# A change to a kernel

A Trainium2 kernel in raw Bass. Each change is traced through the code before it is run; then its result is given, and at the end why.

## The inputs

From the reference program:

~~~python
D_MODEL = 2048
BATCH = 1
SEQ = 256
DEPTH = 2
DEC_BATCH = 1
DEC_SEQ = 32
PAST_LEN = 256
CHUNK = 64
N_MIXERS = 2
N_LRU_LAYERS = (DEPTH + 1) // 2
N_POOL_LAYERS = DEPTH // 2
D_RNN = D_MODEL
LRU_HEADS = 8
LRU_BLOCK = D_RNN // LRU_HEADS
CONV_WIDTH = 4
LRU_C = 8.0
POOL_WINDOWS = (2, 4, 8, 16)
POOL_GROUPS = 4
POOL_GROUP_DIM = D_MODEL // POOL_GROUPS
POOL_STATE = max(POOL_WINDOWS) - 1
MOE_GROUPS = 4
MOE_EXPERTS_PER_GROUP = 4
N_EXPERTS = MOE_GROUPS * MOE_EXPERTS_PER_GROUP
MOE_TOP_K = 2
D_EXPERT = 512
DEEPNORM_ALPHA = (2.0 * DEPTH) ** 0.25
DEEPNORM_BETA = (8.0 * DEPTH) ** -0.25
LN_EPS = 1e-5
kernel_name = "hawk_pool_hmoe_stream_step"
F32 = jnp.float32
~~~

The reference program's inputs, by name, type and shape:

~~~text
x_prompt: float32 [1, 256, 2048]
x_sample: float32 [1, 32, 2048]
state_lru_h: float32 [1, 1, 2048]
state_lru_conv: float32 [1, 1, 3, 2048]
state_pool: float32 [1, 1, 15, 2048]
lru_w_in: float32 [1, 2048, 4096]
lru_conv_w: float32 [1, 4, 2048]
lru_conv_b: float32 [1, 2048]
lru_w_a: float32 [1, 8, 256, 256]
lru_b_a: float32 [1, 8, 256]
lru_w_x: float32 [1, 8, 256, 256]
lru_b_x: float32 [1, 8, 256]
lru_lambda: float32 [1, 2048]
lru_w_out: float32 [1, 2048, 2048]
pool_w: float32 [1, 4, 512, 512]
pool_scale: float32 [1, 2048]
ln_g: float32 [2, 2, 2048]
ln_b: float32 [2, 2, 2048]
moe_router_g_w: float32 [2, 2048, 4]
moe_router_g_b: float32 [2, 4]
moe_router_e_w: float32 [2, 2048, 16]
moe_router_e_b: float32 [2, 16]
moe_w_gate_up: float32 [2, 16, 2048, 1024]
moe_w_down: float32 [2, 16, 512, 2048]
~~~

## The kernel

This version passes the check below. Parts that the changes do not touch are left out, as marked.

~~~python
import numpy as np
import concourse.bass as bass
from concourse import mybir
from contextlib import ExitStack
F32 = mybir.dt.float32
F32R = mybir.dt.float32r
I32 = mybir.dt.int32
ALU = mybir.AluOpType
ACT = mybir.ActivationFunctionType
AX = mybir.AxisListType
D = 2048
KD = D // 128
TP, TS = 256, 32
T = TP + TS
TILES = [(0, 128), (128, 128), (256, 32)]
HEADS = 8
CW = 4
TG = TP + TS + CW - 1
SEAM = TP + CW - 2
UX = TG + CW - 1
NG, NE = 4, 4
FE = 512
KF = FE // 128
W = 96
MORE = T // (W + 1)
PW = 15
PT = TS + PW
ALPHA = 4.0 ** 0.25
EPS = 1e-5
NSLOT, SLOT = 6, 4096
SLOT0 = 4
C_OUT = 3 * HEADS
N_OUT = 8
C_MOE0 = C_OUT + N_OUT
PER_WIN = 24
DN_WIN = 8
C_POOL = C_MOE0 + NG * PER_WIN
C_MOE1 = C_POOL + NG
DONE_MOE0 = C_MOE0
DONE_POOL = DONE_MOE0 + NG * DN_WIN
DONE_MOE1 = DONE_POOL + NG
NPART, PART = 4, 512
PARTS_CHUNK = SLOT // PART
PARTS_GU = 4 * PARTS_CHUNK
PARTS_WIN = NE * PARTS_GU
WINDOW_ORDER = [("gu", 0), ("gu", 1), ("dn", 0), ("gu", 2), ("dn", 1), ("gu", 3), ("dn", 2), ("dn", 3)]
KINDS = [kind for kind, e in WINDOW_ORDER for _ in range(4 if kind == "gu" else 2)]
WINDOW_POS = {we: sum(4 if k == "gu" else 2 for k, _ in WINDOW_ORDER[:i]) for i, we in enumerate(WINDOW_ORDER)}
V_CW, V_CB, V_BA, V_BX, V_LAM, V_LNG, V_LNB, V_SCALE, V_H0, V_CONV0 = 0, 4, 5, 6, 7, 8, 12, 16, 17, 18
def slot_of(n):
    return (n + SLOT0) % NSLOT
def dmas_of(n):
    return 2 if n < C_OUT and n % 3 == 2 else 1
def ready_at(n):
    return 16 * sum(dmas_of(m) for m in range(n % NSLOT, n + 1, NSLOT))
LRU_LINKS = 28
MOE_LINKS = 5
CREDIT = 16
class SelfOrder:
    def __init__(self, eng, sem):
        self.eng, self.sem, self.n, self.i, self.per = eng, sem, 0, None, 0
    def start(self, i, per):
        self.i, self.per, self.n = i, per, 0
    def __call__(self, ins):
        self.n += 1
        ins.then_inc(self.sem, 1)
        self.eng.wait_ge(self.sem, self.n if self.i is None else self.i * self.per + self.n)
    def check(self):
        assert self.n == self.per, (self.n, self.per)
def encoder_step(nc, A, O):
    ctx = ExitStack()
    with ctx:
        def sb(name, shape, dt=F32):
            return ctx.enter_context(nc.sbuf_tensor(name, shape, dt))
        def sem(name):
            return ctx.enter_context(nc.semaphore(name))
        ring = sb("ring", [128, NSLOT, SLOT])
        xT = sb("xT", [128, KD, T])
        z = xT
        xtok = sb("xtok", [128, 3, D])
        arena = sb("arena", [128, 4096])
        prmT = sb("prmT", [128, 24 * KD])
        wrT = sb("wrT", [128, 2, 20, KD])
        brow = sb("brow", [1, 2, 20])
# ... lines 85 to 87 left out
        before = sb("before", [128, 128])
# ... lines 89 to 99 left out
        tiny = sb("tiny", [128, 1])
        mark = sb("mark", [1, 32])
        uext = sb("uext", [128, 2, UX])
        sq = sb("sq", [128, 2, T])
        mean = sb("mean", [128, T])
        rstd = sb("rstd", [128, T])
        nmr = sb("nmr", [128, T])
# ... lines 107 to 124 left out
        ps = ctx.enter_context(nc.psum_tensor("ps", [128, 8, 512], F32))
        def carve(tensor, at, *shape):
            n = int(np.prod(shape))
            v = tensor[:, at:at + n]
            names = " ".join("abc"[:len(shape)])
            kw = {"abc"[i]: s for i, s in enumerate(shape[1:], 1)}
            return v.rearrange(f"p ({names}) -> p {names}", **kw) if len(shape) > 1 else v
        whi = sb("whi", [128, NPART, PART], F32R)
        wlo = sb("wlo", [128, NPART, PART], F32R)
        xhi = sb("xhi", [128, KD, W], F32R)
        xlo = sb("xlo", [128, KD, W], F32R)
        osb = carve(arena, 0, D)
        act = [carve(arena, 2048 + 384 * i, KF, W) for i in range(2)]
        th = carve(arena, 2816, FE)
        P = carve(arena, 3328, 3, W)
        S = carve(arena, 3616, T)
        gslot = carve(arena, 3904, NE)
        prow = carve(sq[:, :, :].rearrange("p a t -> p (a t)"), 0, 3, 128)
        xTf = xT[:, :, :].rearrange("p k t -> p (k t)")
        wbase = [arena, xTf]
        wrow = [(b[0:16, 0:512].rearrange("k (p g) -> k p g", g=4),
                 b[0:16, 512:2560].rearrange("k (p g) -> k p g", g=16)) for b in wbase]
        pstrow = arena[0:120, 2560:2816].rearrange("r (a p) -> r a p", a=2)
        prow_out = arena[0:PT, 0:D]
        UC, GG, GS, TR, TX, AA, TL = [carve(arena, i * 2 * TG, 2, TG) for i in range(7)]
        xtf = xtok[:, :, :].rearrange("p i d -> p (i d)")
        yT = carve(xtf, 0, KD, T)
        PX = PW + TP + PW + TS
# ... lines 153 to 157 left out
        ring_ready = [sem(f"ring_ready{i}") for i in range(NSLOT)]
        chunks_done = sem("chunks_done")
        hi_ready, lo_ready, parts_used = sem("hi_ready"), sem("lo_ready"), sem("parts_used")
# ... lines 161 to 184 left out
        two = range(2)
# ... lines 186 to 192 left out
        aux_full = [sem(f"aux_full{i}") for i in two]
        aux_act = [sem(f"aux_act{i}") for i in two]
        aux_dve = [sem(f"aux_dve{i}") for i in two]
        th_ready = [sem(f"th_ready{i}") for i in two]
        gated = [sem(f"gated{i}") for i in two]
        xhi_ready = [sem(f"xhi_ready{i}") for i in two]
        o_act = [sem(f"o_act{i}") for i in two]
        o_dve = [sem(f"o_dve{i}") for i in two]
        vmoe = [sem(f"vmoe{i}") for i in two]
# ... lines 202 to 212 left out
        def ring_at(n):
            return ring[:, slot_of(n), :]
        block = ctx.enter_context(nc.Block())
        @block.sync
        def _(eng):
# ... lines 218 to 221 left out
            def lru_head(h, hh, it):
                for j in range(3):
# ... lines 224 to 233 left out
                    else:
# ... lines 235 to 237 left out
                        for a, w in enumerate((w_a, w_x)):
                            src = w[bass.ds(h * (256 * 256), 256 * 256)]\
                                .rearrange("(k p j) -> p k j", k=2, p=128)
                            eng.dma_start(dst[:, a * 512:(a + 1) * 512].rearrange("p (k j) -> p k j", k=2), src)\
                               .then_inc(ring_ready[slot_of(n)], 16)
            for hh in range(2):
                lru_head(hh, hh, None)
# ... lines 245 to 248 left out
            for i in range(N_OUT):
                n = C_OUT + i
                eng.wait_ge(chunks_done, n - NSLOT + 1)
                eng.dma_start(ring_at(n).rearrange("p (k c) -> p k c", c=256), w_out[:, :, i * 256:(i + 1) * 256])\
                   .then_inc(ring_ready[slot_of(n)], 16)
            def window_loads(l, group, seq, base, first=False):
                def snap(v):
                    return v if isinstance(v, int) else eng.snap(v)
                n = base
                done = DONE_MOE0 if l == 0 else DONE_MOE1
                for kind, e in WINDOW_ORDER:
                    for c in range(4 if kind == "gu" else 2):
                        w, per_expert, k = (gu_w[l], D * 2 * FE, 4) if kind == "gu" else (dn_w[l], FE * D, 2)
                        at = snap(group * (NE * per_expert) + (e * per_expert + c * 128 * SLOT))
                        p = n - base
                        last = (p - NSLOT) % PER_WIN
                        before_w = 0 if p >= NSLOT else 1
                        upto = KINDS[:last + 1]
                        dn_need = snap(seq * DN_WIN + (done + upto.count("dn") - before_w * DN_WIN))
                        lo_need = snap(seq * PARTS_WIN + (l * NG * PARTS_WIN + CREDIT + PARTS_CHUNK *
                                           (upto.count("gu") - before_w * KINDS.count("gu"))))
                        if first and before_w:
                            eng.wait_ge(chunks_done, snap(seq * DN_WIN + (done - NSLOT + 1 + p)))
                        elif KINDS[last] == "dn":
                            eng.wait_ge(chunks_done, dn_need)
                        else:
                            eng.wait_ge(lo_ready, lo_need)
                        src = w[bass.ds(at, 128 * SLOT)].rearrange("(k p f) -> p k f", k=k, p=128)
                        dst = ring_at(n).rearrange("p (k f) -> p k f", k=k)
                        eng.dma_start(dst, src).then_inc(ring_ready[slot_of(n)], 16)
                        n += 1
            extra = 0
            for l, base in enumerate((C_MOE0, C_MOE1)):
                if l == 1:
                    for g in range(NG):
                        n = C_POOL + g
                        if g < 2:
                            lo_need = eng.snap(extra * PARTS_WIN + (CREDIT + NG * PARTS_WIN - (1 - g) * PARTS_CHUNK))
                            eng.wait_ge(lo_ready, lo_need)
                        else:
                            need = eng.snap(extra * DN_WIN + (DONE_POOL - 4 + (g - 1)))
                            eng.wait_ge(chunks_done, need)
                        eng.dma_start(ring_at(n)[:, 0:2048].rearrange("p (k j) -> p k j", k=4), pool_w[g])\
                           .then_inc(ring_ready[slot_of(n)], 16)
                window_loads(l, 0, extra, base, first=True)
                with eng.Fori(1, NG) as w:
# ... lines 295 to 328 left out
        def _(eng):
# ... lines 330 to 337 left out
            def rows(v, src):
                r0, q = (v % 8) * KD, v // 8
                eng.dma_start(prow[r0:r0 + src.shape[0], q, :], src).then_inc(prm_in, 16)
# ... lines 341 to 414 left out
            def layer_norm(n, vec):
                for k in range(KD):
                    if n in (0, 2):
                        eng.wait_ge(z_ready[n], k + 1)
                    elif k == 0:
                        eng.wait_ge(zall[n], 1)
                    if k >= 2:
                        eng.wait_ge(sq_used[n], k - 1)
                    eng.activation(sq[:, k % 2, :], z[:, k, :], ACT.Square).then_inc(sq_ready[n], 1)
                eng.wait_ge(var_ready[n], 1)
                eng.activation(rstd[:, :], rstd[:, :], ACT.Sqrt).then_inc(std_ready[n], 1)
                for k in range(KD):
                    if k % 4 == 0:
                        eng.wait_ge(norm_q[n], k // 4 + 1)
                    g, b = (V_LNG + vec) * KD + k, (V_LNB + vec) * KD + k
                    eng.activation(xT[:, k, :], z[:, k, :], ACT.Identity, scale=prmT[:, g:g + 1],
                                   bias=prmT[:, b:b + 1]).then_inc(x_ready[n], 1)
            def moe(l):
# ... lines 433 to 438 left out
                if l == 0:
                    eng.wait_ge(cstT_full, 1)
                    eng.activation(cstT[:, :], ps[:, 2, 0:128], ACT.Copy).then_inc(cstT_ready, 1)
                    eng.wait_ge(cstT_ready, 1)
                    dst = [O["lru_conv_prompt"][0, 0, k] for k in range(3)] + [O["lru_conv_sample"][0, 0, k] for k in range(3)]
# ... lines 444 to 446 left out
                eng.wait_ge(route_ready[l], 1)
                n_win = eng.value_load(route_i[0:1, l, 0:1], min_val=NG, max_val=NG + MORE)
                base = C_MOE0 if l == 0 else C_MOE1
                done = DONE_MOE0 if l == 0 else DONE_MOE1
                with eng.Fori(0, n_win) as w:
                    seq = w if l == 0 else w + act_extra[0]
                    def high_parts(e, part):
                        n0 = base + WINDOW_POS["gu", e]
                        for q in part:
                            n, at = n0 + q // PARTS_CHUNK, q % PARTS_CHUNK
                            if at == 0:
                                eng.wait_ge(ring_ready[slot_of(n)], seq * 64 + ready_at(n))
                            eng.wait_ge(parts_used, seq * PARTS_WIN + ((l * NG + 0) * PARTS_WIN + e * PARTS_GU + q + 1))
                            eng.activation(whi[:, q % NPART, :], ring_at(n)[:, at * PART:(at + 1) * PART], ACT.Copy)\
                               .then_inc(hi_ready, 1)
                    def transposed(e):
                        eng.wait_ge(aux_full[l], w * 26 + (7 + e))
                        eng.activation(act[e % 2][:, :, :].rearrange("p f w -> p (f w)"), ps[:, 6 + e % 2, 0:KF * W],
                                       ACT.Copy).then_inc(aux_act[l], 1)
                    high_parts(0, range(NPART))
                    eng.wait_ge(aux_full[l], w * 26 + 1)
                    eng.activation(S[0:W, :], ps[0:W, 6, 0:T], ACT.Copy).then_inc(aux_act[l], 1)
                    eng.wait_ge(aux_full[l], w * 26 + 2)
                    eng.activation(gslot[0:W, :], ps[0:W, 7, 0:NE], ACT.Copy, scale=0.5).then_inc(aux_act[l], 1)
                    for q in range(4):
                        eng.wait_ge(aux_full[l], w * 26 + (3 + q))
                        eng.activation(xhi[:, 4 * q:4 * q + 4, :],
                                       ps[:, 6 + q % 2, 0:4 * W].rearrange("p (k w) -> p k w", k=4), ACT.Copy)\
                           .then_inc(xhi_ready[l], 1)
                    for e in range(NE):
                        high_parts(e, range(NPART if e == 0 else 0, PARTS_GU))
                        if e >= 1:
                            transposed(e - 1)
                        eng.wait_ge(parts_used, seq * PARTS_WIN + (l * NG * PARTS_WIN + NPART + (e + 1) * PARTS_GU))
                        eng.activation(th[0:W, :], ps[0:W, 0, :], ACT.Tanh, scale=0.5).then_inc(th_ready[l], 1)
                    transposed(3)
                    eng.wait_ge(chunks_done, seq * DN_WIN + (done + DN_WIN))
                    for b in range(2):
                        last = eng.activation(osb[0:W, b * 512:(b + 1) * 512], ps[0:W, 2 + b, :], ACT.Copy)
                    last.then_inc(o_act[l], 1)
                if l == 0:
                    act_extra.append(eng.snap(n_win - NG))
# ... lines 489 to 506 left out
        def _(eng):
# ... lines 508 to 585 left out
            def layer_norm(n):
                for k in range(KD):
                    eng.wait_ge(sq_ready[n], k + 1)
                    mm(ps[:, 6, 0:T], onesd[:, :], sq[:, k % 2, :], start=(k == 0), stop=(k == KD - 1))\
                        .then_inc(sq_used[n], 1)
                eng.wait_ge(zsum_ready[n], 1)
                mm(ps[:, 7, 0:T], onesd[:, :], zsum[:, :], start=True, stop=True).then_inc(stat_done[n], 1)
            def moe(l):
# ... lines 594 to 620 left out
                n_win = eng.value_load(route_i[0:1, l, 0:1], min_val=NG, max_val=NG + MORE)
                with eng.Fori(0, n_win) as w:
                    seq = w if l == 0 else w + pe_extra[0]
                    def gate_up(e, chunks):
                        if chunks[0] == 0:
                            eng.wait_ge(gated[l], w * 4 + (e + 1))
                        for c in chunks:
                            if e == 0:
                                eng.wait_ge(aux_dve[l], w * 20 + (3 + c))
                            for q in range(c * PARTS_CHUNK, (c + 1) * PARTS_CHUNK):
                                k, half, buf = q // 2, q % 2, q % NPART
                                eng.wait_ge(lo_ready, seq * PARTS_WIN + (l * NG * PARTS_WIN + CREDIT + e * PARTS_GU + q + 1))
                                o = ps[0:W, half, :]
                                mm(o, xhi[:, k, :], whi[:, buf, :], start=(k == 0), stop=False)
                                mm(o, xlo[:, k, :], whi[:, buf, :], start=False, stop=False)
                                mm(o, xhi[:, k, :], wlo[:, buf, :], start=False, stop=(k == KD - 1))\
                                    .then_inc(parts_used, 1)
                    def transpose_act(e):
                        eng.wait_ge(gated[l], w * 4 + (e + 2))
                        if e < 2:
                            eng.wait_ge(aux_dve[l], w * 20 + (5 + e))
                        else:
                            eng.wait_ge(aux_act[l], w * 6 + (1 + e))
                        for f in range(KF):
                            last = nc.tensor.transpose(ps[:, 6 + e % 2, f * W:(f + 1) * W],
                                                       th[0:W, f * 128:(f + 1) * 128], ident[0:W, 0:W])
                        last.then_inc(aux_full[l], 1)
                    def down(e, chunks):
                        if chunks[0] == 0:
                            eng.wait_ge(aux_act[l], w * 6 + (3 + e))
                            if e == 0:
                                eng.wait_ge(o_act[l], w + 1)
                                eng.wait_ge(o_dve[l], w + 1)
                        for c in chunks:
                            n = base + WINDOW_POS["dn", e] + c
                            eng.wait_ge(ring_ready[slot_of(n)], seq * 64 + ready_at(n))
                            wv = ring_at(n).rearrange("p (k f) -> p k f", k=2)
                            for kk in range(2):
                                for j in range(4):
                                    last = mm(ps[0:W, 2 + j, :], act[e % 2][:, 2 * c + kk, :],
                                              wv[:, kk, j * 512:(j + 1) * 512],
                                              start=(e == 0 and c == 0 and kk == 0),
                                              stop=(e == 3 and c == 1 and kk == 1))
                            last.then_inc(chunks_done, 1)
                    eng.wait_ge(P_ready[l], w + 1)
                    eng.wait_ge(aux_dve[l], w * 20 + 1)
                    for i, (t0, m) in enumerate(TILES):
                        last = nc.tensor.transpose(ps[0:W, 6, t0:t0 + m], P[0:m, i, :], ident[0:m, 0:m])
                    last.then_inc(aux_full[l], 1)
                    eng.wait_ge(aux_dve[l], w * 20 + 2)
                    for i in range(3):
                        last = mm(ps[0:W, 7, 0:NE], P[:, i, :], gate4[:, i, :], start=(i == 0), stop=(i == 2))
                    last.then_inc(aux_full[l], 1)
                    for q in range(4):
                        if q < 2:
                            eng.wait_ge(aux_act[l], w * 6 + (1 + q))
                        else:
                            eng.wait_ge(aux_dve[l], w * 20 + (1 + q))
                        for b in range(4):
                            k = 4 * q + b
                            for i in range(3):
                                last = mm(ps[:, 6 + q % 2, b * W:(b + 1) * W], xtok[:, i, k * 128:(k + 1) * 128],
                                          P[:, i, :], start=(i == 0), stop=(i == 2))
                        last.then_inc(aux_full[l], 1)
                    gate_up(0, range(4))
                    for e in range(3):
                        gate_up(e + 1, range(3))
                        transpose_act(e)
                        gate_up(e + 1, range(3, 4))
                        if e < 2:
                            down(e, range(2))
                    down(2, range(1))
                    transpose_act(3)
                    down(2, range(1, 2))
                    down(3, range(2))
                    eng.wait_ge(o_act[l], w + 2)
                    eng.wait_ge(o_dve[l], w + 2)
                    for j in range(KD):
                        if j < 2:
                            eng.wait_ge(aux_act[l], w * 6 + (5 + j))
                        else:
                            eng.wait_ge(aux_dve[l], w * 20 + (5 + j))
                        mm(ps[:, 6 + j % 2, 0:T], osb[0:W, j * 128:(j + 1) * 128], S[0:W, :], start=True, stop=True)\
                            .then_inc(aux_full[l], 1)
                if l == 0:
                    pe_extra.append(eng.snap(n_win - NG))
# ... lines 707 to 735 left out
        def _(eng):
            V = nc.vector
            link = SelfOrder(eng, vself)
            TS_, TT_, STT = V.tensor_scalar, V.tensor_tensor, V.scalar_tensor_tensor
# ... lines 740 to 754 left out
            def signal(s, n=1):
                marks.append(0)
                c = len(marks)
                V.memset(mark[0:1, c:c + 1], 0.0).then_inc(s, n)
# ... lines 759 to 803 left out
                    def prm(v, b):
                        return prmT[:, bass.ds(h * 2 + (b + v * KD), 1)]
# ... lines 806 to 850 left out
            def layer_norm(n):
                V.tensor_reduce(zsum[:, :], z[:, :, :].rearrange("p k t -> p t k"), AX.X, ALU.add)\
                    .then_inc(zsum_ready[n], 1)
                eng.wait_ge(stat_done[n], 1)
                link(V.tensor_copy(mean[:, :], ps[:, 7, 0:T]))
                link(TT_(nmr[:, :], mean[:, :], mean[:, :], ALU.mult))
                link(STT(nmr[:, :], ps[:, 6, 0:T], EPS, nmr[:, :], ALU.add, ALU.subtract))
                TS_(rstd[:, :], nmr[:, :], EPS * 0.5, None, ALU.max).then_inc(var_ready[n], 1)
                eng.wait_ge(std_ready[n], 1)
                link(V.reciprocal(rstd[:, :], rstd[:, :]))
                link(STT(nmr[:, :], mean[:, :], -1.0, rstd[:, :], ALU.mult, ALU.mult))
                for q in range(4):
                    zq = z[:, 4 * q:4 * q + 4, :]
                    link(TT_(zq, zq, rstd[:, :].unsqueeze(1).to_broadcast([128, 4, T]), ALU.mult))
                    TT_(zq, zq, nmr[:, :].unsqueeze(1).to_broadcast([128, 4, T]), ALU.add).then_inc(norm_q[n], 1)
            def bc(v, n):
                return v.to_broadcast([128, 3, n])
            def first_max(out, v, m, tmp, tmp1):
                link(V.tensor_reduce(m[:, :, 0], v[:, :, :], AX.X, ALU.max))
                link(TT_(tmp[:, :, :], v[:, :, :], bc(m[:, :, :], 4), ALU.is_equal))
                fw = firstw[:, :].unsqueeze(1).to_broadcast([128, 3, 4])
                link(TT_(tmp[:, :, :], tmp[:, :, :], fw, ALU.mult))
                link(V.tensor_reduce(tmp1[:, :, 0], tmp[:, :, :], AX.X, ALU.max))
                link(TT_(out[:, :, :], tmp[:, :, :], bc(tmp1[:, :, :], 4), ALU.is_equal))
            def moe(l):
# ... lines 876 to 945 left out
                def one_hot():
                    for i in range(3):
                        ins = TS_(P[:, i, :], iota_f[:, 0:W], slotno[:, i, :], None, ALU.is_equal)
                    return ins.then_inc(P_ready[l], 1)
                one_hot()
                eng.wait_ge(ax_ready[l], KD)
                eng.wait_ge(route_ready[l], 1)
                n_win = eng.value_load(route_i[0:1, l, 0:1], min_val=NG, max_val=NG + MORE)
                base = C_MOE0 if l == 0 else C_MOE1
                done = DONE_MOE0 if l == 0 else DONE_MOE1
                with eng.Fori(0, n_win) as w:
                    seq = w if l == 0 else w + dve_extra[0]
                    lk = SelfOrder(eng, vmoe[l])
                    lk.start(w, MOE_LINKS)
                    def low_parts(e, part):
                        n0 = base + WINDOW_POS["gu", e]
                        for q in part:
                            n, at = n0 + q // PARTS_CHUNK, q % PARTS_CHUNK
                            eng.wait_ge(hi_ready, seq * PARTS_WIN + (l * NG * PARTS_WIN + e * PARTS_GU + q + 1))
                            TT_(wlo[:, q % NPART, :], ring_at(n)[:, at * PART:(at + 1) * PART],
                                whi[:, q % NPART, :].bitcast(F32), ALU.subtract).then_inc(lo_ready, 1)
                    low_parts(0, range(NPART))
                    for q in range(4):
                        eng.wait_ge(xhi_ready[l], w * 4 + (q + 1))
                        TT_(xlo[:, 4 * q:4 * q + 4, :], ps[:, 6 + q % 2, 0:4 * W].rearrange("p (k w) -> p k w", k=4),
                            xhi[:, 4 * q:4 * q + 4, :].bitcast(F32), ALU.subtract).then_inc(aux_dve[l], 1)
                    for e in range(NE):
                        low_parts(e, range(NPART if e == 0 else 0, PARTS_GU))
                        eng.wait_ge(th_ready[l], w * 4 + (e + 1))
                        lk(STT(th[0:W, :], th[0:W, :], 1.0, ps[0:W, 0, :], ALU.add, ALU.mult))
                        if e == 0:
                            eng.wait_ge(aux_act[l], w * 6 + 2)
                        STT(th[0:W, :], th[0:W, :], gslot[0:W, e:e + 1], ps[0:W, 1, :], ALU.mult, ALU.mult)\
                            .then_inc(gated[l], 1)
                    lk(TS_(slotno[:, :, :], slotno[:, :, :], -float(W), None, ALU.add))
                    one_hot()
                    eng.wait_ge(P_ready[l], w + 2)
                    eng.wait_ge(chunks_done, seq * DN_WIN + (done + DN_WIN))
                    for b in range(2, 4):
                        ins = V.tensor_copy(osb[0:W, b * 512:(b + 1) * 512], ps[0:W, 2 + b, :])
                    ins.then_inc(o_dve[l], 1)
                    for j in range(KD):
                        eng.wait_ge(aux_full[l], w * 26 + (11 + j))
                        TT_(z[:, j, :], z[:, j, :], ps[:, 6 + j % 2, 0:T], ALU.add).then_inc(aux_dve[l], 1)
                    lk.check()
                signal(zall[1 + 2 * l], 1)
                eng.wait_ge(zall[1 + 2 * l], 1)
                if l == 0:
                    dve_extra.append(eng.snap(n_win - NG))
            def pool_add(g, extra):
                eng.wait_ge(pst_full, g + 1)
                link(TS_(z[:, 4 * g:4 * g + 4, :], xT[:, 4 * g:4 * g + 4, :], ALPHA, None, ALU.mult))
                eng.wait_ge(chunks_done, extra * DN_WIN + (DONE_POOL + g + 1))
                for b in range(4):
                    k = 4 * g + b
                    c = V_SCALE * KD + k
                    STT(z[:, k, :], ps[:, b, 0:T], prmT[:, c:c + 1], z[:, k, :], ALU.mult, ALU.add)\
                        .then_inc(z_ready[2], 1)
# ... lines 1004 to 1010 left out
            for g in range(NG):
# ... lines 1012 to 1032 left out
                    .then_inc(pool_diff, 1)
                eng.wait_ge(pool_diff, g + 1)
                if g >= 1:
                    pool_add(g - 1, dve_extra[0])
            pool_add(NG - 1, dve_extra[0])
            eng.wait_ge(z_ready[2], KD)
            layer_norm(2)
            link(V.memset(xtok[:, 2, :], 0.0))
# ... lines 1041 to 1043 left out
_INS = ["x_prompt", "x_sample", "state_lru_h", "state_lru_conv", "state_pool", "lru_w_in", "lru_conv_w", "lru_conv_b",
        "lru_w_a", "lru_b_a", "lru_w_x", "lru_b_x", "lru_lambda", "lru_w_out", "pool_w", "pool_scale", "ln_g", "ln_b",
        "moe_router_g_w", "moe_router_g_b", "moe_router_e_w", "moe_router_e_b", "moe_w_gate_up", "moe_w_down"]
_OUTS = [("y_prompt", (1, TP, D)), ("y_sample", (1, TS, D)), ("lru_h_prompt", (1, 1, D)),
         ("lru_conv_prompt", (1, 1, CW - 1, D)), ("pool_prompt", (1, 1, PW, D)), ("lru_h_sample", (1, 1, D)),
         ("lru_conv_sample", (1, 1, CW - 1, D)), ("pool_sample", (1, 1, PW, D))]
def kernel(**inputs):
    import concourse.bacc as bacc
    from concourse.bass_utils import run_bass_kernel_spmd as run
    nc = bacc.Bacc("TRN2", target_bir_lowering=False, num_devices=1)
    arrays = {f"in_{name}": np.ascontiguousarray(inputs[name]) for name in _INS}
    A = {name: nc.dram_tensor(f"in_{name}", arrays[f"in_{name}"].shape, F32, kind="ExternalInput").ap() for name in _INS}
    O = {name: nc.dram_tensor(f"out_{name}", shape, F32, kind="ExternalOutput").ap() for name, shape in _OUTS}
    encoder_step(nc, A, O)
    r = run(nc, [arrays], core_ids=[0])
    return tuple(r.results[0][f"out_{name}"] for name, _ in _OUTS)
~~~

## The check

Each version is built for the chip and then run in the instruction-level simulator with its race detector on. The run must end, and the outputs must be finite and agree with the reference within bounds. A version can fail by a data race, a semaphore race, a deadlock, NaN or inf, wrong values, a read of memory that it has not written, or a refusal by the build. The simulator fills memory that was never written with NaN and refuses most reads of bytes that still belong to an earlier tile.

## Change 1, to the kernel above

~~~diff
--- before.py
+++ after.py
@@ -33,19 +33,21 @@
 N_OUT = 8
 C_MOE0 = C_OUT + N_OUT
 PER_WIN = 24
-DN_WIN = 8
 C_POOL = C_MOE0 + NG * PER_WIN
 C_MOE1 = C_POOL + NG
-DONE_MOE0 = C_MOE0
-DONE_POOL = DONE_MOE0 + NG * DN_WIN
-DONE_MOE1 = DONE_POOL + NG
 NPART, PART = 4, 512
 PARTS_CHUNK = SLOT // PART
-PARTS_GU = 4 * PARTS_CHUNK
-PARTS_WIN = NE * PARTS_GU
+PARTS_WIN = PER_WIN * PARTS_CHUNK
 WINDOW_ORDER = [("gu", 0), ("gu", 1), ("dn", 0), ("gu", 2), ("dn", 1), ("gu", 3), ("dn", 2), ("dn", 3)]
-KINDS = [kind for kind, e in WINDOW_ORDER for _ in range(4 if kind == "gu" else 2)]
-WINDOW_POS = {we: sum(4 if k == "gu" else 2 for k, _ in WINDOW_ORDER[:i]) for i, we in enumerate(WINDOW_ORDER)}
+CHUNKS_OF = {"gu": 4, "dn": 2}
+WINDOW_POS = {we: sum(CHUNKS_OF[k] for k, _ in WINDOW_ORDER[:i]) for i, we in enumerate(WINDOW_ORDER)}
+WINDOW_PARTS = [(kind, e, q) for kind, e in WINDOW_ORDER for q in range(CHUNKS_OF[kind] * PARTS_CHUNK)]
+GU_END = [(WINDOW_POS["gu", e] + CHUNKS_OF["gu"]) * PARTS_CHUNK for e in range(NE)]
+SILU_AT = {end + NPART - 1: e for e, end in enumerate(GU_END)}
+TRANSPOSE_AT = {end + PARTS_CHUNK: e for e, end in enumerate(GU_END)}
+ACT_AT = {end + PARTS_CHUNK + NPART - 1: e for e, end in enumerate(GU_END)}
+def gate_bank(e):
+    return 2 if e == 0 else 0
 V_CW, V_CB, V_BA, V_BX, V_LAM, V_LNG, V_LNB, V_SCALE, V_H0, V_CONV0 = 0, 4, 5, 6, 7, 8, 12, 16, 17, 18
 def slot_of(n):
     return (n + SLOT0) % NSLOT
@@ -55,7 +57,7 @@
     return 16 * sum(dmas_of(m) for m in range(n % NSLOT, n + 1, NSLOT))
 LRU_LINKS = 28
 MOE_LINKS = 5
-CREDIT = 16
+CREDIT = NSLOT * PARTS_CHUNK
 class SelfOrder:
     def __init__(self, eng, sem):
         self.eng, self.sem, self.n, self.i, self.per = eng, sem, 0, None, 0
@@ -78,7 +80,7 @@
         xT = sb("xT", [128, KD, T])
         z = xT
         xtok = sb("xtok", [128, 3, D])
-        arena = sb("arena", [128, 4096])
+        arena = sb("arena", [128, 12 * TG])
         prmT = sb("prmT", [128, 24 * KD])
         wrT = sb("wrT", [128, 2, 20, KD])
         brow = sb("brow", [1, 2, 20])
@@ -100,7 +102,8 @@
         tiny = sb("tiny", [128, 1])
         mark = sb("mark", [1, 32])
         uext = sb("uext", [128, 2, UX])
-        sq = sb("sq", [128, 2, T])
+        sqm = sb("sqm", [128, 2 * TG])
+        sq = sqm[:, 0:2 * T].rearrange("p (a t) -> p a t", a=2)
         mean = sb("mean", [128, T])
         rstd = sb("rstd", [128, T])
         nmr = sb("nmr", [128, T])
@@ -133,20 +136,22 @@
         wlo = sb("wlo", [128, NPART, PART], F32R)
         xhi = sb("xhi", [128, KD, W], F32R)
         xlo = sb("xlo", [128, KD, W], F32R)
+        acthi = sb("acthi", [128, 2, KF * W], F32R)
+        actlo = sb("actlo", [128, 2, KF * W], F32R)
         osb = carve(arena, 0, D)
-        act = [carve(arena, 2048 + 384 * i, KF, W) for i in range(2)]
-        th = carve(arena, 2816, FE)
-        P = carve(arena, 3328, 3, W)
-        S = carve(arena, 3616, T)
-        gslot = carve(arena, 3904, NE)
-        prow = carve(sq[:, :, :].rearrange("p a t -> p (a t)"), 0, 3, 128)
+        th = carve(arena, 2048, FE)
+        P = carve(arena, 2560, 3, W)
+        S = carve(arena, 2848, T)
+        gslot = carve(arena, 3136, NE)
+        prow = carve(sqm, 0, 3, 128)
         xTf = xT[:, :, :].rearrange("p k t -> p (k t)")
         wbase = [arena, xTf]
         wrow = [(b[0:16, 0:512].rearrange("k (p g) -> k p g", g=4),
                  b[0:16, 512:2560].rearrange("k (p g) -> k p g", g=16)) for b in wbase]
         pstrow = arena[0:120, 2560:2816].rearrange("r (a p) -> r a p", a=2)
         prow_out = arena[0:PT, 0:D]
-        UC, GG, GS, TR, TX, AA, TL = [carve(arena, i * 2 * TG, 2, TG) for i in range(7)]
+        UC, GG, GS, TR, TX, AA = [carve(arena, i * 2 * TG, 2, TG) for i in range(6)]
+        TL = carve(sqm, 0, 2, TG)
         xtf = xtok[:, :, :].rearrange("p i d -> p (i d)")
         yT = carve(xtf, 0, KD, T)
         PX = PW + TP + PW + TS
@@ -195,6 +200,7 @@
         aux_dve = [sem(f"aux_dve{i}") for i in two]
         th_ready = [sem(f"th_ready{i}") for i in two]
         gated = [sem(f"gated{i}") for i in two]
+        actlo_ready = [sem(f"actlo_ready{i}") for i in two]
         xhi_ready = [sem(f"xhi_ready{i}") for i in two]
         o_act = [sem(f"o_act{i}") for i in two]
         o_dve = [sem(f"o_dve{i}") for i in two]
@@ -251,28 +257,26 @@
                 eng.wait_ge(chunks_done, n - NSLOT + 1)
                 eng.dma_start(ring_at(n).rearrange("p (k c) -> p k c", c=256), w_out[:, :, i * 256:(i + 1) * 256])\
                    .then_inc(ring_ready[slot_of(n)], 16)
+            def parts_before(l, p):
+                return CREDIT + l * NG * PARTS_WIN + p * PARTS_CHUNK
             def window_loads(l, group, seq, base, first=False):
                 def snap(v):
                     return v if isinstance(v, int) else eng.snap(v)
                 n = base
-                done = DONE_MOE0 if l == 0 else DONE_MOE1
                 for kind, e in WINDOW_ORDER:
-                    for c in range(4 if kind == "gu" else 2):
+                    for c in range(CHUNKS_OF[kind]):
                         w, per_expert, k = (gu_w[l], D * 2 * FE, 4) if kind == "gu" else (dn_w[l], FE * D, 2)
                         at = snap(group * (NE * per_expert) + (e * per_expert + c * 128 * SLOT))
                         p = n - base
-                        last = (p - NSLOT) % PER_WIN
-                        before_w = 0 if p >= NSLOT else 1
-                        upto = KINDS[:last + 1]
-                        dn_need = snap(seq * DN_WIN + (done + upto.count("dn") - before_w * DN_WIN))
-                        lo_need = snap(seq * PARTS_WIN + (l * NG * PARTS_WIN + CREDIT + PARTS_CHUNK *
-                                           (upto.count("gu") - before_w * KINDS.count("gu"))))
-                        if first and before_w:
-                            eng.wait_ge(chunks_done, snap(seq * DN_WIN + (done - NSLOT + 1 + p)))
-                        elif KINDS[last] == "dn":
-                            eng.wait_ge(chunks_done, dn_need)
+                        if p >= NSLOT:
+                            eng.wait_ge(lo_ready, snap(seq * PARTS_WIN + parts_before(l, p - NSLOT + 1)))
+                        elif first and l == 0:
+                            eng.wait_ge(chunks_done, n - NSLOT + 1)
+                        elif first and p >= NSLOT - NG:
+                            eng.wait_ge(chunks_done, C_MOE0 + (p - 1))
                         else:
-                            eng.wait_ge(lo_ready, lo_need)
+                            last = p - NSLOT + (NG if first else 0)
+                            eng.wait_ge(lo_ready, snap(seq * PARTS_WIN + parts_before(l, last + 1)))
                         src = w[bass.ds(at, 128 * SLOT)].rearrange("(k p f) -> p k f", k=k, p=128)
                         dst = ring_at(n).rearrange("p (k f) -> p k f", k=k)
                         eng.dma_start(dst, src).then_inc(ring_ready[slot_of(n)], 16)
@@ -282,12 +286,8 @@
                 if l == 1:
                     for g in range(NG):
                         n = C_POOL + g
-                        if g < 2:
-                            lo_need = eng.snap(extra * PARTS_WIN + (CREDIT + NG * PARTS_WIN - (1 - g) * PARTS_CHUNK))
-                            eng.wait_ge(lo_ready, lo_need)
-                        else:
-                            need = eng.snap(extra * DN_WIN + (DONE_POOL - 4 + (g - 1)))
-                            eng.wait_ge(chunks_done, need)
+                        need = eng.snap(extra * PARTS_WIN + parts_before(1, g - NSLOT + 1))
+                        eng.wait_ge(lo_ready, need)
                         eng.dma_start(ring_at(n)[:, 0:2048].rearrange("p (k j) -> p k j", k=4), pool_w[g])\
                            .then_inc(ring_ready[slot_of(n)], 16)
                 window_loads(l, 0, extra, base, first=True)
@@ -447,23 +447,18 @@
                 eng.wait_ge(route_ready[l], 1)
                 n_win = eng.value_load(route_i[0:1, l, 0:1], min_val=NG, max_val=NG + MORE)
                 base = C_MOE0 if l == 0 else C_MOE1
-                done = DONE_MOE0 if l == 0 else DONE_MOE1
                 with eng.Fori(0, n_win) as w:
                     seq = w if l == 0 else w + act_extra[0]
-                    def high_parts(e, part):
-                        n0 = base + WINDOW_POS["gu", e]
-                        for q in part:
-                            n, at = n0 + q // PARTS_CHUNK, q % PARTS_CHUNK
-                            if at == 0:
-                                eng.wait_ge(ring_ready[slot_of(n)], seq * 64 + ready_at(n))
-                            eng.wait_ge(parts_used, seq * PARTS_WIN + ((l * NG + 0) * PARTS_WIN + e * PARTS_GU + q + 1))
-                            eng.activation(whi[:, q % NPART, :], ring_at(n)[:, at * PART:(at + 1) * PART], ACT.Copy)\
-                               .then_inc(hi_ready, 1)
-                    def transposed(e):
-                        eng.wait_ge(aux_full[l], w * 26 + (7 + e))
-                        eng.activation(act[e % 2][:, :, :].rearrange("p f w -> p (f w)"), ps[:, 6 + e % 2, 0:KF * W],
-                                       ACT.Copy).then_inc(aux_act[l], 1)
-                    high_parts(0, range(NPART))
+                    parts0 = l * NG * PARTS_WIN + NPART
+                    def high_part(i):
+                        n, at = base + i // PARTS_CHUNK, i % PARTS_CHUNK
+                        if at == 0:
+                            eng.wait_ge(ring_ready[slot_of(n)], seq * 64 + ready_at(n))
+                        eng.wait_ge(parts_used, seq * PARTS_WIN + (parts0 - NPART + i + 1))
+                        eng.activation(whi[:, i % NPART, :], ring_at(n)[:, at * PART:(at + 1) * PART], ACT.Copy)\
+                           .then_inc(hi_ready, 1)
+                    for i in range(NPART):
+                        high_part(i)
                     eng.wait_ge(aux_full[l], w * 26 + 1)
                     eng.activation(S[0:W, :], ps[0:W, 6, 0:T], ACT.Copy).then_inc(aux_act[l], 1)
                     eng.wait_ge(aux_full[l], w * 26 + 2)
@@ -473,14 +468,19 @@
                         eng.activation(xhi[:, 4 * q:4 * q + 4, :],
                                        ps[:, 6 + q % 2, 0:4 * W].rearrange("p (k w) -> p k w", k=4), ACT.Copy)\
                            .then_inc(xhi_ready[l], 1)
-                    for e in range(NE):
-                        high_parts(e, range(NPART if e == 0 else 0, PARTS_GU))
-                        if e >= 1:
-                            transposed(e - 1)
-                        eng.wait_ge(parts_used, seq * PARTS_WIN + (l * NG * PARTS_WIN + NPART + (e + 1) * PARTS_GU))
-                        eng.activation(th[0:W, :], ps[0:W, 0, :], ACT.Tanh, scale=0.5).then_inc(th_ready[l], 1)
-                    transposed(3)
-                    eng.wait_ge(chunks_done, seq * DN_WIN + (done + DN_WIN))
+                    for i in range(NPART, PARTS_WIN):
+                        if i in SILU_AT:
+                            e = SILU_AT[i]
+                            eng.wait_ge(parts_used, seq * PARTS_WIN + (parts0 + GU_END[e]))
+                            eng.activation(th[0:W, :], ps[0:W, gate_bank(e), :], ACT.Tanh, scale=0.5)\
+                               .then_inc(th_ready[l], 1)
+                        if i in ACT_AT:
+                            e = ACT_AT[i]
+                            eng.wait_ge(aux_full[l], w * 26 + (7 + e))
+                            eng.activation(acthi[:, e % 2, :], ps[:, 6 + e % 2, 0:KF * W], ACT.Copy)\
+                               .then_inc(aux_act[l], 1)
+                        high_part(i)
+                    eng.wait_ge(parts_used, seq * PARTS_WIN + (parts0 + PARTS_WIN))
                     for b in range(2):
                         last = eng.activation(osb[0:W, b * 512:(b + 1) * 512], ps[0:W, 2 + b, :], ACT.Copy)
                     last.then_inc(o_act[l], 1)
@@ -621,47 +621,16 @@
                 n_win = eng.value_load(route_i[0:1, l, 0:1], min_val=NG, max_val=NG + MORE)
                 with eng.Fori(0, n_win) as w:
                     seq = w if l == 0 else w + pe_extra[0]
-                    def gate_up(e, chunks):
-                        if chunks[0] == 0:
-                            eng.wait_ge(gated[l], w * 4 + (e + 1))
-                        for c in chunks:
-                            if e == 0:
-                                eng.wait_ge(aux_dve[l], w * 20 + (3 + c))
-                            for q in range(c * PARTS_CHUNK, (c + 1) * PARTS_CHUNK):
-                                k, half, buf = q // 2, q % 2, q % NPART
-                                eng.wait_ge(lo_ready, seq * PARTS_WIN + (l * NG * PARTS_WIN + CREDIT + e * PARTS_GU + q + 1))
-                                o = ps[0:W, half, :]
-                                mm(o, xhi[:, k, :], whi[:, buf, :], start=(k == 0), stop=False)
-                                mm(o, xlo[:, k, :], whi[:, buf, :], start=False, stop=False)
-                                mm(o, xhi[:, k, :], wlo[:, buf, :], start=False, stop=(k == KD - 1))\
-                                    .then_inc(parts_used, 1)
                     def transpose_act(e):
                         eng.wait_ge(gated[l], w * 4 + (e + 2))
                         if e < 2:
                             eng.wait_ge(aux_dve[l], w * 20 + (5 + e))
                         else:
-                            eng.wait_ge(aux_act[l], w * 6 + (1 + e))
+                            eng.wait_ge(actlo_ready[l], w * 4 + (e - 1))
                         for f in range(KF):
                             last = nc.tensor.transpose(ps[:, 6 + e % 2, f * W:(f + 1) * W],
                                                        th[0:W, f * 128:(f + 1) * 128], ident[0:W, 0:W])
                         last.then_inc(aux_full[l], 1)
-                    def down(e, chunks):
-                        if chunks[0] == 0:
-                            eng.wait_ge(aux_act[l], w * 6 + (3 + e))
-                            if e == 0:
-                                eng.wait_ge(o_act[l], w + 1)
-                                eng.wait_ge(o_dve[l], w + 1)
-                        for c in chunks:
-                            n = base + WINDOW_POS["dn", e] + c
-                            eng.wait_ge(ring_ready[slot_of(n)], seq * 64 + ready_at(n))
-                            wv = ring_at(n).rearrange("p (k f) -> p k f", k=2)
-                            for kk in range(2):
-                                for j in range(4):
-                                    last = mm(ps[0:W, 2 + j, :], act[e % 2][:, 2 * c + kk, :],
-                                              wv[:, kk, j * 512:(j + 1) * 512],
-                                              start=(e == 0 and c == 0 and kk == 0),
-                                              stop=(e == 3 and c == 1 and kk == 1))
-                            last.then_inc(chunks_done, 1)
                     eng.wait_ge(P_ready[l], w + 1)
                     eng.wait_ge(aux_dve[l], w * 20 + 1)
                     for i, (t0, m) in enumerate(TILES):
@@ -682,22 +651,37 @@
                                 last = mm(ps[:, 6 + q % 2, b * W:(b + 1) * W], xtok[:, i, k * 128:(k + 1) * 128],
                                           P[:, i, :], start=(i == 0), stop=(i == 2))
                         last.then_inc(aux_full[l], 1)
-                    gate_up(0, range(4))
-                    for e in range(3):
-                        gate_up(e + 1, range(3))
-                        transpose_act(e)
-                        gate_up(e + 1, range(3, 4))
-                        if e < 2:
-                            down(e, range(2))
-                    down(2, range(1))
-                    transpose_act(3)
-                    down(2, range(1, 2))
-                    down(3, range(2))
+                    for i, (kind, e, q) in enumerate(WINDOW_PARTS):
+                        if i in TRANSPOSE_AT:
+                            transpose_act(TRANSPOSE_AT[i])
+                        if kind == "gu":
+                            k, half = q // 2, q % 2
+                            o = ps[0:W, gate_bank(e) + half, :]
+                            hi, lo = xhi[:, k, :], xlo[:, k, :]
+                            start, stop = k == 0, k == KD - 1
+                            if e == 0 and q == 0:
+                                eng.wait_ge(o_act[l], w + 1)
+                                eng.wait_ge(o_dve[l], w + 1)
+                            elif q == 0:
+                                eng.wait_ge(gated[l], w * 4 + (1 if e == 1 else e + 1))
+                            if e == 0 and q % 8 == 0:
+                                eng.wait_ge(aux_dve[l], w * 20 + (3 + q // 8))
+                        else:
+                            f, j = q // 4, q % 4
+                            o = ps[0:W, 2 + j, :]
+                            hi, lo = (a[:, e % 2, f * W:(f + 1) * W] for a in (acthi, actlo))
+                            start, stop = e == 0 and f == 0, e == NE - 1 and f == KF - 1
+                            if q == 0:
+                                eng.wait_ge(actlo_ready[l], w * 4 + (e + 1))
+                        eng.wait_ge(lo_ready, seq * PARTS_WIN + (l * NG * PARTS_WIN + CREDIT + i + 1))
+                        mm(o, hi, whi[:, i % NPART, :], start=start, stop=False)
+                        mm(o, lo, whi[:, i % NPART, :], start=False, stop=False)
+                        mm(o, hi, wlo[:, i % NPART, :], start=False, stop=stop).then_inc(parts_used, 1)
                     eng.wait_ge(o_act[l], w + 2)
                     eng.wait_ge(o_dve[l], w + 2)
                     for j in range(KD):
                         if j < 2:
-                            eng.wait_ge(aux_act[l], w * 6 + (5 + j))
+                            eng.wait_ge(actlo_ready[l], w * 4 + (3 + j))
                         else:
                             eng.wait_ge(aux_dve[l], w * 20 + (5 + j))
                         mm(ps[:, 6 + j % 2, 0:T], osb[0:W, j * 128:(j + 1) * 128], S[0:W, :], start=True, stop=True)\
@@ -952,35 +936,41 @@
                 eng.wait_ge(route_ready[l], 1)
                 n_win = eng.value_load(route_i[0:1, l, 0:1], min_val=NG, max_val=NG + MORE)
                 base = C_MOE0 if l == 0 else C_MOE1
-                done = DONE_MOE0 if l == 0 else DONE_MOE1
                 with eng.Fori(0, n_win) as w:
                     seq = w if l == 0 else w + dve_extra[0]
                     lk = SelfOrder(eng, vmoe[l])
                     lk.start(w, MOE_LINKS)
-                    def low_parts(e, part):
-                        n0 = base + WINDOW_POS["gu", e]
-                        for q in part:
-                            n, at = n0 + q // PARTS_CHUNK, q % PARTS_CHUNK
-                            eng.wait_ge(hi_ready, seq * PARTS_WIN + (l * NG * PARTS_WIN + e * PARTS_GU + q + 1))
-                            TT_(wlo[:, q % NPART, :], ring_at(n)[:, at * PART:(at + 1) * PART],
-                                whi[:, q % NPART, :].bitcast(F32), ALU.subtract).then_inc(lo_ready, 1)
-                    low_parts(0, range(NPART))
+                    def low_part(i):
+                        n, at = base + i // PARTS_CHUNK, i % PARTS_CHUNK
+                        eng.wait_ge(hi_ready, seq * PARTS_WIN + (l * NG * PARTS_WIN + i + 1))
+                        TT_(wlo[:, i % NPART, :], ring_at(n)[:, at * PART:(at + 1) * PART],
+                            whi[:, i % NPART, :].bitcast(F32), ALU.subtract).then_inc(lo_ready, 1)
+                    for i in range(NPART):
+                        low_part(i)
                     for q in range(4):
                         eng.wait_ge(xhi_ready[l], w * 4 + (q + 1))
                         TT_(xlo[:, 4 * q:4 * q + 4, :], ps[:, 6 + q % 2, 0:4 * W].rearrange("p (k w) -> p k w", k=4),
                             xhi[:, 4 * q:4 * q + 4, :].bitcast(F32), ALU.subtract).then_inc(aux_dve[l], 1)
-                    for e in range(NE):
-                        low_parts(e, range(NPART if e == 0 else 0, PARTS_GU))
-                        eng.wait_ge(th_ready[l], w * 4 + (e + 1))
-                        lk(STT(th[0:W, :], th[0:W, :], 1.0, ps[0:W, 0, :], ALU.add, ALU.mult))
-                        if e == 0:
-                            eng.wait_ge(aux_act[l], w * 6 + 2)
-                        STT(th[0:W, :], th[0:W, :], gslot[0:W, e:e + 1], ps[0:W, 1, :], ALU.mult, ALU.mult)\
-                            .then_inc(gated[l], 1)
+                    for i in range(NPART, PARTS_WIN):
+                        if i in SILU_AT:
+                            e = SILU_AT[i]
+                            hg, hv = ps[0:W, gate_bank(e), :], ps[0:W, gate_bank(e) + 1, :]
+                            eng.wait_ge(th_ready[l], w * 4 + (e + 1))
+                            lk(STT(th[0:W, :], th[0:W, :], 1.0, hg, ALU.add, ALU.mult))
+                            if e == 0:
+                                eng.wait_ge(aux_act[l], w * 6 + 2)
+                            STT(th[0:W, :], th[0:W, :], gslot[0:W, e:e + 1], hv, ALU.mult, ALU.mult)\
+                                .then_inc(gated[l], 1)
+                        if i in ACT_AT:
+                            e = ACT_AT[i]
+                            eng.wait_ge(aux_act[l], w * 6 + (3 + e))
+                            TT_(actlo[:, e % 2, :], ps[:, 6 + e % 2, 0:KF * W], acthi[:, e % 2, :].bitcast(F32),
+                                ALU.subtract).then_inc(actlo_ready[l], 1)
+                        low_part(i)
                     lk(TS_(slotno[:, :, :], slotno[:, :, :], -float(W), None, ALU.add))
                     one_hot()
                     eng.wait_ge(P_ready[l], w + 2)
-                    eng.wait_ge(chunks_done, seq * DN_WIN + (done + DN_WIN))
+                    eng.wait_ge(parts_used, seq * PARTS_WIN + (l * NG * PARTS_WIN + NPART + PARTS_WIN))
                     for b in range(2, 4):
                         ins = V.tensor_copy(osb[0:W, b * 512:(b + 1) * 512], ps[0:W, 2 + b, :])
                     ins.then_inc(o_dve[l], 1)
@@ -992,10 +982,10 @@
                 eng.wait_ge(zall[1 + 2 * l], 1)
                 if l == 0:
                     dve_extra.append(eng.snap(n_win - NG))
-            def pool_add(g, extra):
+            def pool_add(g):
                 eng.wait_ge(pst_full, g + 1)
                 link(TS_(z[:, 4 * g:4 * g + 4, :], xT[:, 4 * g:4 * g + 4, :], ALPHA, None, ALU.mult))
-                eng.wait_ge(chunks_done, extra * DN_WIN + (DONE_POOL + g + 1))
+                eng.wait_ge(chunks_done, C_MOE0 + g + 1)
                 for b in range(4):
                     k = 4 * g + b
                     c = V_SCALE * KD + k
@@ -1033,8 +1023,8 @@
                     .then_inc(pool_diff, 1)
                 eng.wait_ge(pool_diff, g + 1)
                 if g >= 1:
-                    pool_add(g - 1, dve_extra[0])
-            pool_add(NG - 1, dve_extra[0])
+                    pool_add(g - 1)
+            pool_add(NG - 1)
             eng.wait_ge(z_ready[2], KD)
             layer_norm(2)
             link(V.memset(xtok[:, 2, :], 0.0))
~~~

### Trace

1. Hunks in order.
   - Constants: `DN_WIN`, `DONE_*`, `KINDS` go; `PARTS_WIN` becomes 24*8 = 192; `WINDOW_PARTS`, `GU_END`, `SILU_AT`, `TRANSPOSE_AT`, `ACT_AT`, `gate_bank` arrive; `CREDIT` goes 16 to 48.
   - Buffers: `arena` is 12*291 = 3492 words; `sqm` holds `sq`, `prow`, `TL`; `acthi`/`actlo` are new; `th`, `P`, `S`, `gslot` move.
   - Semaphore `actlo_ready`.
   - Sync: ring waits move from `chunks_done` to `lo_ready`.
   - ACT, PE, DVE: down chunks go through `whi`/`wlo` too; expert 0's gate is in banks 2 and 3.
   - `pool_add` waits on `C_MOE0 + g + 1`.

2. Tables. `WINDOW_POS` is gu0 0, gu1 4, dn0 8, gu2 10, dn1 14, gu3 16, dn2 20, dn3 22. `GU_END` = 32, 64, 112, 160. SILU at 35, 67, 115, 163; transposes at 40, 72, 120, 168; ACT_AT at 43, 75, 123, 171. Down starts at parts 64, 112, 160, 176. `WINDOW_PARTS` has 4*32 + 4*16 = 192 entries.

3. Can a ring load overwrite a chunk still being read? Only ACT and DVE now read window chunks, and `low_part` follows `hi_ready`, so `lo_ready` covers both. For p = 6 the wait is 48 + 1*8: chunk 0 split. For p = 0 of a later window it is w*192 + 48 - 40: chunk 18 of the window before, same slot (24 is a multiple of 6). Each is exact.

4. First loads. Layer 0, p = 0: n = 32, `chunks_done` >= 27, so chunk 26 is done. Pool g = 0 waits for 48 + 768 + extra*192 - 40, the last window's chunk 18, which is n - 6. Layer 1, p = 0: last = -2, `parts_before(1, -1)`, chunk 22 done; p = 1 chunk 23; p = 2 needs `chunks_done` 33, pool chunk 0; p = 5 needs 36, pool chunk 3. Chunks 0 to 31 and four pool chunks give 36 in all, so `pool_add`'s 33 + g agrees. The pool's PE lines and the issue of the credits are left out; the passing code already offset its `lo_ready` waits by `CREDIT`.

5. Buffers `whi`/`wlo`. `high_part(i)` waits for `parts_used` >= i + 1 over a credit of 4, so part i - 4 is multiplied. `low_part(i)` waits `hi_ready` >= i + 1, which carries that order on. PE waits `lo_ready` >= 48 + i + 1. Part 191, then part 0 of the next window, follow with seq*192.

6. Deadlock at SILU? ACT before part 35 waits for `parts_used` 4 + 32. PE needs splits 0 to 31; ACT and DVE have issued 0 to 34. DVE then waits `th_ready`, which ACT gives before `high_part(35)`. No cycle.

7. Deadlock at the transposes? PE before part 40 waits `gated` w*4 + 2, given by DVE before its part 35. ACT before part 43 waits `aux_full` w*26 + 7; PE reaches 40 with splits to 39, and DVE issues to 42. Part 64 waits `actlo_ready` 1, given at 43. Last case: transpose 168, copy 171, dn3 at 176. Every consumer lies behind its producer.

8. Banks 0 to 3. Expert 0's gate waits `o_act` and `o_dve` w + 1, so the previous output banks are evacuated. Dn0 overwrites banks 2 and 3 after `actlo_ready` 1, which follows `gated` and its reads. Expert 1 waits `gated` w*4 + 1 (last window's expert 3), expert 2 waits w*4 + 3 (expert 1), expert 3 waits w*4 + 4. While SILU 1 reads banks 0 and 1, PE is in dn0 on banks 2 to 5.

9. Does the first window's bank 2 write meet the ACT read of `ps[:, 2, 0:128]`? ACT waits `cstT_ready` before its loop, and PE's first gate matmul needs `lo_ready` 49, behind ACT's `hi_ready`. Ordered. Layer 1's pool reads precede the DVE splits likewise.

10. Banks 6 and 7. `aux_dve` 5 and 6 are xlo q = 2 and 3 on a credit of 2, matching banks 6 and 7. Expert 2's transpose waits `actlo_ready` w*4 + 1, expert 3's w*4 + 2; combine j = 0 and 1 wait 3 and 4. `aux_full` is 1+1+4+4+16 = 26, `aux_act` 1+1+4 = 6, and `MOE_LINKS` 4+1 = 5.

11. Reuse of `acthi`/`actlo`: expert 2 writes at 123 after `aux_full` from PE's part 120, behind dn0 (64 to 79). The Trainium skill's TensorE page says matmuls complete in program order, so the increment covers those reads. `th` is likewise transposed before the next tanh. `gslot` next window: ACT's final `parts_used` wait lies behind every `gated`.

12. Arithmetic of dn. Chunk layout is k*2048 + f; part q has row block q//4 and column block q%4. `f, j = q // 4, q % 4` agrees, and `acthi[:, e % 2, f*W:(f+1)*W]` is the old `2*c + kk`. Start clears each of banks 2 to 5 once (e = 0, f = 0); stop is at e = 3, f = 3. Gate groups have closed in banks 2 and 3. Every operand is F32R written by ACT or DVE, as with `xhi`/`xlo`, and the DVE subtract has one PSUM input.

13. Layout. Arena: `th` 2048-2560, `P` 2560-2848, `S` 2848-3136, `gslot` to 3140, all under 3492; six LRU views fill it exactly. `P` is written on all partitions by `one_hot`. `TL` is 582 words, all of `sqm`; `prow` must have been transposed before `TL` is written. The LRU head lines that write `TL` are left out; the head reads `prmT`, which comes from `prow`. `sq` is next written in layer norm after `z_ready`. Lines 153-157, which may carve `arena`, are also left out.

14. Space: growth is 6144 + 24 - 2416 = 3752 bytes per partition. The printed tensors sum to about 203 KB of about 212,800 bytes, but several declarations are left out, so the total cannot be formed.

15. Weighing. No fault was found on any printed line. The riskiest new access is expert 0's gate in banks 2 and 3, which the down sums share; `eng.wait_ge(actlo_ready[l], w * 4 + (e + 1))` and the `o_act`/`o_dve` waits close it. What remains is unseen: SBUF space, and `TL` against `prow`. The forecast is a pass.

Verdict before the run: it passes the check (chance of passing: 79 in 100).

### Result

The version passed the check.

## Why change 1 passed

A near version failed with a data race:

~~~text
RaceCondition: Single-core race (core 0)
WRITE(ring) without proper synchronization with prior op READ(ring) which is DVE instruction #1244, but this WRITE is only synchronized with DVE instructions through #1243. The current op is SDMA packets on HWDGE queue of SP (qSPDynamicHW) engines 0,1,2,3,4,5,6,7,8,9,10,11,12,13,14,15 (#143 on engine 0).
Prior Instruction I-8817 : DVE TensorTensor wait:S[hi_ready]>=R[DVE_tmp_8814] out=[dt.float32r@wlo_set:[[2048, 128], [1, 512]]] in=[dt.float32@ring_set+16384:[[24576, 128], [1, 512]], dt.float32@whi_set:[[2048, 128], [1, 512]]] op=AluOpType.subtract  update:S[lo_ready]++1
[cut]
~~~

From that version to this one:

~~~diff
--- before.py
+++ after.py
@@ -269,10 +269,13 @@
                         at = snap(group * (NE * per_expert) + (e * per_expert + c * 128 * SLOT))
                         p = n - base
-                        if first and l == 0 and p < NSLOT:
+                        if p >= NSLOT:
+                            eng.wait_ge(lo_ready, snap(seq * PARTS_WIN + parts_before(l, p - NSLOT + 1)))
+                        elif first and l == 0:
                             eng.wait_ge(chunks_done, n - NSLOT + 1)
-                        elif first and 2 <= p < NSLOT:
+                        elif first and p >= NSLOT - NG:
                             eng.wait_ge(chunks_done, C_MOE0 + (p - 1))
                         else:
-                            eng.wait_ge(lo_ready, snap(seq * PARTS_WIN + parts_before(l, p - NSLOT + 1)))
+                            last = p - NSLOT + (NG if first else 0)
+                            eng.wait_ge(lo_ready, snap(seq * PARTS_WIN + parts_before(l, last + 1)))
                         src = w[bass.ds(at, 128 * SLOT)].rearrange("(k p f) -> p k f", k=k, p=128)
                         dst = ring_at(n).rearrange("p (k f) -> p k f", k=k)
~~~

The easiest place to break is the seam where layer 1's first window follows the pool chunks. Four pool chunks sit between the windows. The first loads, p = 0 and p = 1, therefore reuse the slots of chunks 22 and 23 of layer 0's last window, not 18 and 19. The line `last = p - NSLOT + (NG if first else 0)` counts them: for p = 0, last = -2, so `parts_before(l, last + 1)` covers chunk 22.

The near version used `p - NSLOT + 1` there, which covers only chunk 18. SP had already waited before the fourth pool load for `parts_before(1, -2)`, which covers chunk 21. That fits the message: the ring write was ordered with DVE through #1243 and not with #1244.

The read's offset 16384, in elements like its row step 24576, is slot 4, first part. Chunk 22 of the last window is n = 126 and layer 1's first load is n = 132; `slot_of` gives 4 for both. The message prints neither n, but the two versions wait differently only at p = 0 and p = 1 of layer 1's first window, and of these only p = 0 writes slot 4.

The rule comes from the code and the checker: a DMA into a slot must wait for the last split that reads it. The passing branch `p >= NSLOT - NG` sends p = 2 to 5 to `chunks_done`, because those slots held pool chunks.

On a chip. No chip run of this version is shown, and a pass in the simulator leaves that open.

The trace in hindsight. The forecast was right. Step 4 decided it: it recounted "last = -2, `parts_before(1, -1)`, chunk 22 done; p = 1 chunk 23", exactly what the near version missed. Steps 4 (credits and pool matmuls), 13 (`prow` against `TL`, the lines that may carve `arena`) and 14 (space) rested partly on left-out lines. The pass settles for the simulator that the space suffices and that no race or wrong value arises there. Step 15 ranked the bank 2 and 3 sharing as riskiest; the near version broke at the seam instead.

To carry over. When a ring's release wait moves to a counter that skips some users of the ring, recount at each seam which chunk last held the slot. Check the first loads after the uncounted chunks separately from the steady loop.
